# Rework of the kernel's opening phase (first modulation column on the tensor engine, weight halves and loads reordered), with the operand ring of the down projection split into three pools

A Trainium2 kernel in Tile, reviewed for correctness before it was run.

## The reference

~~~python
import jax, jax.numpy as jnp
from jax import lax
import numpy as np
D_MODEL = 1024
BATCH = 1
SEQ = 1024
DEPTH = 1
CHUNK = 64
EPS = 1e-6
N_BRANCH = 2
CONV_DIM = D_MODEL
CONV_WIDTH = 3
SSM_EXPAND = 2
D_SSM = SSM_EXPAND * D_MODEL
SSM_HEAD_DIM = 64
SSM_HEADS = D_SSM // SSM_HEAD_DIM
SSM_GROUPS = 8
SSM_STATE = 128
SSM_CONV_WIDTH = 4
SSM_CONV_DIM = D_SSM + 2 * SSM_GROUPS * SSM_STATE
DT_MIN = 1e-3
DT_MAX = 1e-1
D_FF = 4 * D_MODEL
N_MOD = 6
kernel_name = "hybrid_shortconv_ssd_gated_trunk"
def proj_sizes():
    return (N_BRANCH * D_MODEL,
            CONV_DIM, CONV_DIM, CONV_DIM,
            D_SSM,
            SSM_CONV_DIM,
            SSM_HEADS)
def rms_norm(x, w):
    xf = x.astype(jnp.float32)
    y = xf * lax.rsqrt(jnp.mean(xf * xf, axis=-1, keepdims=True) + EPS)
    return (y * w.astype(jnp.float32)).astype(x.dtype)
def causal_depthwise_conv(x, w):
    k = w.shape[0]
    return lax.conv_general_dilated(
        x, w[:, None, :].astype(x.dtype), window_strides=(1,), padding=((k - 1, 0),),
        dimension_numbers=('NWC', 'WIO', 'NWC'), feature_group_count=x.shape[-1])
def ssd_scan(x, a, b, c):
    bsz, seqlen, h, p = x.shape
    g, n = b.shape[-2:]
    r = h // g
    nc = seqlen // CHUNK
    def to_chunks(t):
        return jnp.moveaxis(t.reshape(bsz, nc, CHUNK, *t.shape[2:]), 1, 0)
    xs = (to_chunks(x.reshape(bsz, seqlen, g, r, p)),
          to_chunks(a.reshape(bsz, seqlen, g, r)),
          to_chunks(b), to_chunks(c))
    tril = jnp.tril(jnp.ones((CHUNK, CHUNK), dtype=bool))[None, :, :, None, None]
    def step(state, inp):
        xq, aq, bq, cq = inp
        a_cum = jnp.cumsum(aq, axis=1)
        seg = a_cum[:, :, None] - a_cum[:, None, :]
        decay = jnp.exp(jnp.where(tril, seg, -jnp.inf))
        scores = jnp.einsum('btgn,bsgn->btsg', cq, bq)
        y_diag = jnp.einsum('btsg,btsgr,bsgrp->btgrp', scores, decay, xq)
        y_off = jnp.einsum('btgn,bgrpn->btgrp', cq, state) * jnp.exp(a_cum)[..., None]
        to_end = jnp.exp(a_cum[:, -1:] - a_cum)
        new_state = (state * jnp.exp(a_cum[:, -1])[..., None, None]
                     + jnp.einsum('bsgn,bsgr,bsgrp->bgrpn', bq, to_end, xq))
        return new_state, y_diag + y_off
    state0 = jnp.zeros((bsz, g, r, p, n), jnp.float32)
    _, y = lax.scan(step, state0, xs)
    return jnp.moveaxis(y, 0, 1).reshape(bsz, seqlen, h, p)
def mixer_sublayer(u, w_in, conv_w, ssm_conv_w, ssm_conv_b, dt_bias, a_log, d_skip,
                   ssm_norm_w, w_conv_out, w_ssm_out, w_o):
    bsz, seqlen, _ = u.shape
    proj = u @ w_in
    split_at = [int(v) for v in np.cumsum(proj_sizes())[:-1]]
    gl, cb, cc, cx, z, xbc, dt = jnp.split(proj, split_at, axis=-1)
    y_conv = cb * causal_depthwise_conv(cc * cx, conv_w)
    p_conv = y_conv @ w_conv_out
    xbc = jax.nn.silu(causal_depthwise_conv(xbc, ssm_conv_w) + ssm_conv_b.astype(xbc.dtype))
    xbc = xbc.astype(jnp.float32)
    xs, bs, cs = jnp.split(xbc, [D_SSM, D_SSM + SSM_GROUPS * SSM_STATE], axis=-1)
    xs = xs.reshape(bsz, seqlen, SSM_HEADS, SSM_HEAD_DIM)
    bs = bs.reshape(bsz, seqlen, SSM_GROUPS, SSM_STATE)
    cs = cs.reshape(bsz, seqlen, SSM_GROUPS, SSM_STATE)
    dt = jax.nn.softplus(dt.astype(jnp.float32) + dt_bias.astype(jnp.float32))
    a = -jnp.exp(a_log.astype(jnp.float32))
    y = ssd_scan(xs * dt[..., None], dt * a, bs, cs)
    y = y + d_skip.astype(jnp.float32)[:, None] * xs
    y = y.reshape(bsz, seqlen, D_SSM) * jax.nn.silu(z.astype(jnp.float32))
    yg = y.reshape(bsz, seqlen, SSM_GROUPS, D_SSM // SSM_GROUPS)
    yg = yg * lax.rsqrt(jnp.mean(yg * yg, axis=-1, keepdims=True) + EPS)
    y = (yg.reshape(bsz, seqlen, D_SSM) * ssm_norm_w.astype(jnp.float32)).astype(u.dtype)
    p_ssm = y @ w_ssm_out
    g_conv, g_ssm = jnp.split(jax.nn.sigmoid(gl), 2, axis=-1)
    merged = g_conv * p_conv + g_ssm * p_ssm
    return merged @ w_o
def setup_inputs(seed: int = 0) -> dict:
    key = jax.random.key(seed)
    ks = jax.random.split(key, 24)
    d_proj = sum(proj_sizes())
    f32 = jnp.float32
    def nrm(k, shape, scale):
        return jax.random.normal(k, shape, f32) * scale
    dt0 = jnp.exp(jax.random.uniform(ks[10], (DEPTH, SSM_HEADS), f32,
                                     np.log(DT_MIN), np.log(DT_MAX)))
    dt_bias = dt0 + jnp.log(-jnp.expm1(-dt0))
    return {
        "x": nrm(ks[0], (BATCH, SEQ, D_MODEL), 1.0),
        "c": nrm(ks[1], (BATCH, D_MODEL), 1.0),
        "w_ada": nrm(ks[2], (DEPTH, D_MODEL, N_MOD * D_MODEL), 0.5 * D_MODEL ** -0.5),
        "b_ada": nrm(ks[3], (DEPTH, N_MOD * D_MODEL), 0.02),
        "ln1": 1.0 + nrm(ks[4], (DEPTH, D_MODEL), 0.1),
        "ln2": 1.0 + nrm(ks[5], (DEPTH, D_MODEL), 0.1),
        "w_in": nrm(ks[6], (DEPTH, D_MODEL, d_proj), D_MODEL ** -0.5),
        "conv_w": nrm(ks[7], (DEPTH, CONV_WIDTH, CONV_DIM), CONV_WIDTH ** -0.5),
        "ssm_conv_w": nrm(ks[8], (DEPTH, SSM_CONV_WIDTH, SSM_CONV_DIM), SSM_CONV_WIDTH ** -0.5),
        "ssm_conv_b": nrm(ks[9], (DEPTH, SSM_CONV_DIM), 0.01),
        "dt_bias": dt_bias,
        "a_log": jnp.log(jax.random.uniform(ks[11], (DEPTH, SSM_HEADS), f32, 1.0, 16.0)),
        "d_skip": 1.0 + nrm(ks[12], (DEPTH, SSM_HEADS), 0.1),
        "ssm_norm_w": 1.0 + nrm(ks[13], (DEPTH, D_SSM), 0.1),
        "w_conv_out": nrm(ks[14], (DEPTH, CONV_DIM, D_MODEL), CONV_DIM ** -0.5),
        "w_ssm_out": nrm(ks[15], (DEPTH, D_SSM, D_MODEL), D_SSM ** -0.5),
        "w_o": nrm(ks[16], (DEPTH, D_MODEL, D_MODEL), D_MODEL ** -0.5),
        "w_up": nrm(ks[17], (DEPTH, D_MODEL, D_FF), D_MODEL ** -0.5),
        "w_down": nrm(ks[18], (DEPTH, D_FF, D_MODEL), D_FF ** -0.5),
        "final_norm": 1.0 + nrm(ks[19], (D_MODEL,), 0.1),
    }
def reference(x, c, w_ada, b_ada, ln1, ln2, w_in, conv_w, ssm_conv_w, ssm_conv_b,
              dt_bias, a_log, d_skip, ssm_norm_w, w_conv_out, w_ssm_out, w_o,
              w_up, w_down, final_norm):
    bsz = x.shape[0]
    c_act = jax.nn.silu(c)
    for i in range(DEPTH):
        mod = (c_act @ w_ada[i] + b_ada[i]).reshape(bsz, N_MOD, D_MODEL)[:, :, None, :]
        shift1, scale1, gate1 = mod[:, 0], mod[:, 1], mod[:, 2]
        shift2, scale2, gate2 = mod[:, 3], mod[:, 4], mod[:, 5]
        u = rms_norm(x, ln1[i]) * (1.0 + scale1) + shift1
        mix = mixer_sublayer(u, w_in[i], conv_w[i], ssm_conv_w[i], ssm_conv_b[i], dt_bias[i],
                             a_log[i], d_skip[i], ssm_norm_w[i], w_conv_out[i],
                             w_ssm_out[i], w_o[i])
        x = x + gate1 * mix
        u2 = rms_norm(x, ln2[i]) * (1.0 + scale2) + shift2
        hid = jnp.square(jax.nn.relu(u2 @ w_up[i]))
        x = x + gate2 * (hid @ w_down[i])
    return rms_norm(x, final_norm)
_drawn_inputs = setup_inputs
def setup_inputs(seed=0):
    import zlib
    import numpy as np
    out = dict(_drawn_inputs(seed))
    spreads = {}
    factors = {'ssm_conv_b': 8.0, 'd_skip': 7.332, 'ssm_norm_w': 3.407}
    for name, (base, spread) in spreads.items():
        noise = np.random.default_rng([zlib.crc32(name.encode()), seed]).standard_normal(out[name].shape)
        drawn = base * np.exp(spread * noise) if base else spread * noise
        out[name] = __import__('jax').numpy.asarray(drawn.astype(out[name].dtype))
    for name, factor in factors.items():
        out[name] = (out[name] * factor).astype(out[name].dtype)
    return out
~~~

## The kernel before

This version passed the check below.

Parts that the change does not touch are left out, as marked.

~~~python
import contextlib
import concourse.bass as bass
import concourse.tile as tile
from concourse import mybir
from concourse.masks import make_identity, make_upper_triangular
F32 = mybir.dt.float32
F32R = mybir.dt.float32r
I32 = mybir.dt.int32
AF = mybir.ActivationFunctionType
ALU = mybir.AluOpType
PSUM = bass.MemoryType.PSUM
DRAM = bass.MemoryType.DRAM
P = 128
T = 1024
H = 512
KT = 8
NH = 32
NG = 8
NC_ = 8
EPS = 1e-6
RSQRT_SEED = 0x5F3759DF
NYE = 4
PARTS = ((0, 512, (1, 4, 6)), (512, 256, (1, 3, 4, 6)), (768, 256, (2, 5)))
LN1, LN2, FNORM = 0, 8, 16
CONVW = 24
SCW = CONVW + 24
SCB = SCW + 128
SNW = SCB + 32
BADA = SNW + 16
DSK = BADA + 48
NPAR = DSK + 16
def hybrid_trunk(tc, xT, par, hrows, crow, wada1, wada2, win, wdt, wco, wso, wo, wup, wdt_, wdn, out):
    nc = tc.nc
    pe, act, dve, pool, sp = nc.tensor, nc.scalar, nc.vector, nc.gpsimd, nc.sync
    def tt(o, a, b, op, eng=dve):
        return eng.tensor_tensor(out=o, in0=a, in1=b, op=op)
    def stt(o, a, s, b, op0, op1):
        return dve.scalar_tensor_tensor(out=o, in0=a, scalar=s, in1=b, op0=op0, op1=op1)
    def tsc(o, a, s1, s2, op0, op1, eng=dve):
        return eng.tensor_scalar(out=o, in0=a, scalar1=s1, scalar2=s2, op0=op0, op1=op1)
    hs = [slice(0, H), slice(H, T)]
    cp = tc.alloc_tile_pool(name="const", bufs=1)
    wp = tc.alloc_tile_pool(name="weights", bufs=4)
    dp = tc.alloc_tile_pool(name="scratch", bufs=1, space=DRAM)
    cp2 = tc.alloc_tile_pool(name="const2", bufs=1, side="right")
    mm = tc.alloc_tile_pool(name="mm", bufs=4, space=PSUM)
    prm = cp.tile([P, NPAR], F32, name="prm")
    ident = cp.tile([P, P], F32, name="ident")
    tri = cp.tile([P, P], F32, name="tri")
    ones = cp.tile([P, P], F32, name="ones")
    onec = cp.tile([P, P], F32R, name="onec")
    mcol = cp.tile([P, 48], F32, name="mcol")
    s1c = cp.tile([P, 8], F32, name="s1c")
    s2c = cp.tile([P, 8], F32, name="s2c")
    g1c = cp.tile([P, 8], F32, name="g1c")
    cp.tile([P, 24], F32, name="lpad")
    dcs = cp2.tile([P, 64], F32, name="dc")
    rp = tc.alloc_tile_pool(name="rpad", bufs=1, side="right")
    rp.tile([P, 24], F32, name="rpad")
    gl_d = dp.tile([16, P, T], F32, name="gl_d")
    y_d = dp.tile([16, P, T], F32, name="y_d")
    at_d = dp.tile([8, P, T], F32, name="at_d")
    s_d = dp.tile([8, P, T], F32, name="s_d")
    ac_d = dp.tile([NH, T], F32, name="ac_d")
    ssq_d = dp.tile([NG, T], F32, name="ssq_d")
    rst_d = dp.tile([NG, T], F32, name="rst_d")
    x1_d = dp.tile([8, P, T], F32, name="x1_d")
    hid_d = dp.tile([8, P, T], F32, name="hid_d")
    op_d = dp.tile([3, 4, P, 7, H], F32, name="op_d")
    z_d = dp.tile([16, P, T], F32, name="z_d")
    yc_d = dp.tile([8, P, T], F32, name="yc_d")
    def load_raw(src):
        raw = wp.tile([P, T], F32, name="wraw", bufs=3)
        sp.dma_start(raw, src)
        return raw
    def load_w(src, raw=None, eng=dve):
        if raw is None:
            raw = load_raw(src)
        hi = wp.tile([P, T], F32R, name="whi")
        act.copy(hi, raw)
        lo = wp.tile([P, T], F32R, name="wlo")
        tt(lo, raw, hi.bitcast(F32), ALU.subtract, eng=eng)
        return hi, lo
    def split(hi, lo, src):
        act.copy(hi, src)
        tt(lo, src, hi.bitcast(F32), ALU.subtract)
    def shift_split(hi, lo, src, col):
        act.activation(hi, src, AF.Identity, bias=col)
        return stt(lo, src, col, hi.bitcast(F32), ALU.add, ALU.subtract)
    last_mm = [None]
    def mm3(outs, wh, wl, xh, xl, start, stop):
        for o, h_, l_ in zip(outs, xh, xl):
            pe.matmul(o, lhsT=wh, rhs=h_, start=start, stop=False)
            pe.matmul(o, lhsT=wh, rhs=l_, start=False, stop=False)
        for o, h_ in zip(outs, xh):
            last_mm[0] = pe.matmul(o, lhsT=wl, rhs=h_, start=False, stop=stop)
    def proj(w, xh, xl, nk=KT, base=0, halves=(0, 1), width=H):
        wh, wl = w
        ps = [mm.tile([P, H], F32, name="mm")[:, :width] for _ in halves]
# ... lines 100 to 113 left out
    def strassen_pair(tp_, w0, w1, X, evac, keep=True):
        a, b, c, d = [mm.tile([P, H], F32, name="mm") for _ in range(4)]
# ... lines 116 to 123 left out
        def wsplit(src, n=T):
            hi = wp.tile([P, T], F32R, name="whi")[:, :n]
            act.copy(hi, src)
            lo = wp.tile([P, T], F32R, name="wlo")[:, :n]
# ... lines 128 to 130 left out
        s12 = tp_.tile([P, T], F32, name="s12", bufs=1)
        s34 = tp_.tile([P, T], F32, name="s34", bufs=1)
# ... lines 133 to 139 left out
        cu, cq = [tp_.tile([P, H], F32, name=n) for n in ("cu", "cq")]
# ... lines 141 to 152 left out
        cy = tp_.tile([P, H], F32, name="cy") if keep else cq
# ... lines 154 to 158 left out
    def rsqrt_eps(tp, src, scale, shape, tag):
        if shape[1] <= 8:
            n = shape[1]
            a = tp.tile([P, 32], F32, name=tag)
            m, r, t = a[:, 0:n], a[:, n:2 * n], a[:, 2 * n:3 * n]
        else:
            m, r, t = [tp.tile(shape, F32, name=tag + i) for i in "mrt"]
# ... lines 166 to 173 left out
    class Stats:
# ... lines 175 to 177 left out
        def cols(self, sq, first, last):
            if first:
                self.st = self.pp.tile([P, H], F32, name="st")
# ... lines 181 to 183 left out
        def add(self, src):
            n, self.n = self.n, self.n + 1
            acc = self.nsum and n == 0
            s_ = self.tp.tile([P, H], F32, name="sacc" if acc else f"ssq{self.tag}", bufs=2)[:, :self.w]
# ... lines 188 to 196 left out
            if n == 7:
# ... lines 198 to 200 left out
                dg = self.tp.tile([P, 4, P], F32, name="sdg", bufs=1)[:, 0:nb, :]
                self.dg = tt(dg, ident.unsqueeze(1).broadcast_to([P, nb, P]), r.unsqueeze(2).broadcast_to([P, nb, P]), ALU.mult)
                self.rb = self.pp.tile([P, H], F32, name="st")[:, :self.w]
                pe.matmul(self.rb, lhsT=ones, rhs=dg.rearrange("p j t -> p (j t)"), start=True, stop=True)
    d0 = tc.alloc_tile_pool(name="dtc", bufs=1, side="right")
    dt_t = d0.tile([P, NC_, NH], F32, name="dt_t")
    de_t = d0.tile([P, NC_, NH], F32, name="de_t")
    acum = d0.tile([P, NC_, NH], F32, name="acum")
    edec = d0.tile([P, NC_, NH], F32, name="edec")
    hw = d0.tile([P, 128], F32, name="hw")
    hb = d0.tile([P, 64], F32, name="hb")[:, 0:32]
    z2 = d0.tile([P, NC_ * NH], F32, name="z2")
    up = tc.alloc_tile_pool(name="u", bufs=1, side="right")
    uh = [[up.tile([P, H], F32R, name=f"uh{k}{h}") for h in (0, 1)] for k in range(KT)]
    ul = [[up.tile([P, H], F32R, name=f"ul{k}{h}") for h in (0, 1)] for k in range(KT)]
    cbp = tc.alloc_tile_pool(name="cbp", bufs=1)
    glp = tc.alloc_tile_pool(name="glp", bufs=2)
    xk = {k: tc.alloc_tile_pool(name=f"xk{k}", bufs=1) for k in (3, 2, 1, 0)}
    p0x = tc.alloc_tile_pool(name="p0x", bufs=1)
    p0w = tc.alloc_tile_pool(name="p0w", bufs=4)
    p0 = tc.alloc_tile_pool(name="p0", bufs=2)
    ps0 = tc.alloc_tile_pool(name="ps0", bufs=2, space=PSUM)
    cb = cbp.tile([P, T], F32, name="cb")
    ct = glp.tile([P, T], F32, name="ct", tag="glt")
    dve.memset(ones, 1.0)
    dve.tensor_copy(onec, ones)
    make_identity(nc, ident)
    make_upper_triangular(nc, tri, val=1.0, diag=True)
    crw = glp.tile([1, T], F32, name="crw", tag="glt")
    block = nc.cur_bb.bb.instructions
    head = len(block)
    sp.dma_start(crw, crow)
    sp.dma_start(prm, par)
    rows_c = [mm.tile([P, H], F32, name="mm") for _ in (0, 1)]
    wps = mm.tile([P, H], F32, name="mm")
    def warm(n):
        for _ in range(n):
            pe.matmul(wps[:, 0:P], lhsT=ones, rhs=ones, start=True, stop=True)
    warm(3)
    for h in (0, 1):
        pe.matmul(rows_c[h], lhsT=ones[0:1, :], rhs=crw[:, hs[h]], start=True, stop=True)
    xt = [[xk[k % 4].tile([P, H], F32, name=f"x{k}{h}") for h in (0, 1)] for k in range(KT)]
    wa = {}
    def load_x(h):
        for k in range(KT):
            sp.dma_start(xt[k][h], xT[k, :, hs[h]])
    def load_ada(j):
        for q in (1, 0):
            wa[j, q] = p0.tile([P, T], F32, name="wada", bufs=4)
            sp.dma_start(wa[j, q], wada1[j, :, q])
    whs, wls, raws = [], [], []
    def load_f(f):
        raws.append(load_raw(win[f]))
        pl, nh, nl, n = (wp, "whi", "wlo", None) if f < 4 else (p0w, "whx", "wlx", None)
        whs.append(pl.tile([P, T], F32R, name=nh, bufs=n))
        wls.append(pl.tile([P, T], F32R, name=nl, bufs=n))
    def halves_of(f):
        act.copy(whs[f], raws[f])
        act.mul(wls[f], raws[f], -1.0)
        pool.dma_start(wls[f], win[f], accum_op=ALU.add)
    def gemv(w_, o):
        return dve.tensor_tensor_reduce(out=w_, in0=w_, in1=cb, scale=0.5, scalar=prm[:, BADA + o:BADA + o + 1],
                                        op0=ALU.mult, op1=ALU.add, accum_out=mcol[:, o:o + 1])
    load_x(0)
    load_ada(0)
    for f in range(3):
        load_f(f)
    load_ada(1)
    for f in range(3, 6):
        load_f(f)
    load_ada(2)
    accs = {}
    def square(h, k):
        sq = p0.tile([P, H], F32, name="ssq" if k else "sacc", bufs=2 if k else 1)
        act.activation(sq, xt[k][h], AF.Square)
        if k:
            tt(accs[h], accs[h], sq, ALU.add)
        else:
            accs[h] = sq
    st = ps0.tile([P, H], F32, name="st")
    def sums(h):
        for j in range(4):
            pe.matmul(st[:, 4 * h + j:4 * h + j + 1], lhsT=accs[h][:, j * P:j * P + P], rhs=ones[:, 0:1],
                      start=h == j == 0, stop=True, skip_group_check=True)
    def root(h):
        r = rsqrt_eps(p0, st[:, 4 * h:4 * h + 4], 1.0 / T, [P, 4], "nst")
        dg = p0.tile([P, 4, P], F32, name="sdg", tag="ssq", bufs=2)
        tt(dg, ident.unsqueeze(1).broadcast_to([P, 4, P]), r.unsqueeze(2).broadcast_to([P, 4, P]), ALU.mult)
        return dg
    def spread(dg):
        ps = ps0.tile([P, H], F32, name="st")
        pe.matmul(ps, lhsT=ones, rhs=dg.rearrange("p j t -> p (j t)"), start=True, stop=True)
        return ps
    def keep_rb(ps):
        rb = p0x.tile([P, H], F32, name=f"rb{len(rbs)}")
        act.copy(rb, ps)
        rbs.append(rb)
    def scale_col(j):
        gemv(wa[j, 1], 8 + j)
        stt(s1c[:, j:j + 1], mcol[:, 8 + j:9 + j], 1.0, prm[:, LN1 + j:LN1 + j + 1], ALU.add, ALU.mult)
    def scaled(j, h, rb=None):
        x_ = xt[j][h]
        stt(x_, x_, s1c[:, j:j + 1], rbs[h] if rb is None else rb, ALU.mult, ALU.mult)
    def shift_hi(j, h):
        act.activation(uh[j][h], xt[j][h], AF.Identity, bias=mcol[:, j:j + 1])
    def shift_lo(j, h):
        return stt(ul[j][h], xt[j][h], mcol[:, j:j + 1], uh[j][h].bitcast(F32), ALU.add, ALU.subtract)
    sps = {}
    def part(js, fs, h, kinds=(0, 1, 2)):
        for f in fs:
            if (f, h) not in sps:
                pl, nm = (mm, "mm") if (f < 4) == (h == 0) else (ps0, "sx" if f % 4 < 2 else "st")
                sps[f, h] = pl.tile([P, H], F32, name=nm)
        for j in js:
            for f in fs:
                for i in kinds:
                    w_, v_ = ((whs, uh), (whs, ul), (wls, uh))[i]
                    pe.matmul(sps[f, h], lhsT=w_[f][:, j * P:j * P + P], rhs=v_[j][h], start=j == i == 0,
                              stop=j == KT - 1 and i == 2, skip_group_check=True)
    def gl_half(f, h):
        t = glp.tile([P, T], F32, name="glt")
        for i in (0, 1):
            act.activation(t[:, hs[i]], sps[f + i, h], AF.Tanh, scale=0.5)
            act.dma_start(gl_d[f + i][:, hs[h]], t[:, hs[i]])
    rbs = []
    warm(9)
    for k in range(KT):
        square(0, k)
    for h in (0, 1):
        act.activation(ct[:, hs[h]], rows_c[h], AF.Tanh, scale=0.5)
        stt(cb[:, hs[h]], ct[:, hs[h]], 1.0, rows_c[h], ALU.add, ALU.mult)
    sums(0)
    warm(8)
    halves_of(0)
    dg = root(0)
    ps = spread(dg)
    halves_of(1)
    warm(10)
    scale_col(0)
    scaled(0, 0, ps)
    keep_rb(ps)
    gemv(wa[0, 0], 0)
    shift_hi(0, 0)
    halves_of(2)
    halves_of(3)
    for j in range(1, KT):
        scale_col(j)
        shift_lo(j - 1, 0)
        if j == 1:
            for i in (0, 1):
                part((0,), range(4), 0, (i,))
        scaled(j, 0)
        gemv(wa[j, 0], j)
        shift_hi(j, 0)
        if j == 1:
            load_ada(3)
            load_x(1)
            halves_of(4)
        if j == 2:
            load_ada(4)
            load_f(6)
            load_f(7)
            part((1,), range(4), 0, (0, 1))
            part((0, 1), range(4), 0, (2,))
            halves_of(5)
        if j == 3:
            load_ada(5)
            part((2,), range(4), 0)
            part((0, 1, 2), (4, 5), 0, (0, 1))
            square(1, 0)
            square(1, 1)
            halves_of(6)
        if j == 4:
            load_ada(6)
            part((3,), range(4), 0)
            part((3,), (4, 5), 0, (0, 1))
            part((0, 1, 2, 3), (4, 5), 0, (2,))
            for k in (2, 3, 4):
                square(1, k)
            halves_of(7)
            part((0, 1, 2, 3), (6,), 0, (0, 1))
        if j == 5:
            load_ada(7)
            part((4,), range(6), 0)
            part((4,), (6,), 0, (0, 1))
            for k in (5, 6, 7):
                square(1, k)
            part((0, 1, 2, 3, 4), (6,), 0, (2,))
            sums(1)
        if j == 6:
            part((5,), range(7), 0)
            dg = root(1)
        if j == 7:
            keep_rb(spread(dg))
            part((6,), range(7), 0)
            part(range(7), (7,), 0)
    shift_lo(7, 0)
    part((7,), range(8), 0)
    scaled(0, 1)
    for j in range(KT):
        shift_hi(j, 1)
        if j < KT - 1:
            scaled(j + 1, 1)
        rdy = shift_lo(j, 1)
        if j < 4:
            gl_half(2 * j, 0)
        part((j,), range(4, 8), 1)
    for f in (0, 2):
        for f_ in (f, f + 1):
            part(range(KT), (f_,), 1)
    last_of = {}
    pinned = {e_.engine for e_ in (pe, act, dve, sp)}
    for i_ in block[head:]:
        if i_.engine in pinned:
            if i_.engine in last_of:
                tc.add_manual_dep(i_, last_of[i_.engine].name, mybir.DependencyInfo(
# ... lines 417 to 420 left out
    p0.release()
    p0w.release()
    p0x.release()
    tks, X = [], {n: [] for n in ("11", "21", "22", "T1", "T2", "T3", "T4")}
    dc1 = dcs[:, 8:12]
    tt(dc1, mcol[:, 4:8], mcol[:, 0:4], ALU.subtract)
    for k in range(4):
        tks.append(tc.alloc_tile_pool(name=f"tk{k}", bufs=1, side="right", reuse_waits="tile"))
        with tc.issue_after(rdy.ins):
            ts4 = tops_of(xt[k] + xt[k + 4], mcol[:, 4 + k:5 + k], dc1[:, k:k + 1])
        for i, t in enumerate(ts4):
            o = [tks[-1].tile([P, H], F32R, name=f"t{i}{j}") for j in (0, 1)]
            split(*o, t)
            X[f"T{i + 1}"].append(o)
        X["11"].append([uh[k][0], ul[k][0]])
        X["21"].append([uh[k + 4][0], ul[k + 4][0]])
        X["22"].append([uh[k + 4][1], ul[k + 4][1]])
        xk[k].release()
    p0d = tc.alloc_tile_pool(name="p0d", bufs=1, reuse_waits="tile")
    wdr = p0d.tile([P, KT, NH], F32, name="wdr")
    sp.dma_start(wdr, wdt)
    wd = p0d.tile([P, KT, 2 * NH], F32R, name="wd")
    act.copy(wd[:, :, 0:NH], wdr)
    tt(wd[:, :, NH:2 * NH], wdr, wd[:, :, 0:NH].bitcast(F32), ALU.subtract)
    dtT = p0d.tile([2 * NH, T], F32, name="dtT", tag="dact")
    for h in (0, 1):
        ps = ps0.tile([P, H], F32, name="st")
# ... lines 448 to 451 left out
    sel = p0d.tile([2 * NH, NH], F32, name="sel")
    tt(sel, ident[:2 * NH, 0:NH], ident[:2 * NH, NH:2 * NH], ALU.add)
    ps = ps0.tile([P, H], F32, name="st")
# ... lines 455 to 460 left out
    pe1 = tc.alloc_tile_pool(name="pe1", bufs=2, reuse_waits="tile")
    gem = iter(range(32))
    def gemvs(n):
        for _, i in zip(range(n), gem):
            w_ = pe1.tile([P, T + 32], F32, name="wv", bufs=1)[:, 0:T]
# ... lines 466 to 469 left out
    def dt_chain():
        dc_ = pe1.tile([P, T + 32], F32, name="wv", bufs=1)
# ... lines 472 to 493 left out
    for f in range(8, 16, 2):
        ts_ = [glp.tile([P, T], F32, name="glt") for _ in (0, 1)]
# ... lines 496 to 504 left out
    for g in range(NG):
        ts_ = [glp.tile([P, T], F32, name="glt") for _ in (0, 1)]
# ... lines 507 to 521 left out
    for f0 in range(0, NYE, 2):
        ys_ = []
        for f in (f0, f0 + 1):
            y = glp.tile([P, T], F32, name="glt")
            v = pe1.tile([P, T + 32], F32, name="wv", bufs=1)
# ... lines 527 to 546 left out
    p0e = tc.alloc_tile_pool(name="p0e", bufs=1, reuse_waits="tile")
    ps1 = tc.alloc_tile_pool(name="ps1", bufs=2, space=PSUM)
    with tc.issue_after(last_mm[0].ins):
        strict = p0e.tile([P, P], F32, name="strict")
        tsc(strict, tri, -1.0, 1.0, ALU.mult, ALU.add)
        ps = ps1.tile([P, H], F32, name="st")
        pe.matmul(ps[:, :C2], lhsT=tri, rhs=z2, start=True, stop=True)
        act.copy(acum.rearrange("p c h -> p (c h)"), ps[:, :C2])
        ps = ps1.tile([P, H], F32, name="st")
        pe.matmul(ps[:, :C2], lhsT=strict, rhs=z2, start=True, stop=True)
        pe.matmul(ps[:, C2:2 * C2], lhsT=ones, rhs=z2, start=True, stop=True)
        v = p0e.tile([P, C2], F32, name="v")
# ... lines 559 to 561 left out
        acT = p0e.tile([NH, T], F32, name="acT", tag="dact")
        for h in (0, 1):
            ps = ps1.tile([P, H], F32, name="st")
# ... lines 565 to 572 left out
    p2g = [tc.alloc_tile_pool(name=f"p2g{i}", bufs=1, reuse_waits="tile") for i in (0, 1)]
    p2 = tc.alloc_tile_pool(name="p2", bufs=2, reuse_waits="tile")
    p2t = tc.alloc_tile_pool(name="p2t", bufs=2, reuse_waits="tile")
    pcf = tc.alloc_tile_pool(name="pcf", bufs=2, reuse_waits="tile")
    psA = tc.alloc_tile_pool(name="psA", bufs=2, space=PSUM)
    psB = tc.alloc_tile_pool(name="psB", bufs=1, space=PSUM)
    psC = tc.alloc_tile_pool(name="psC", bufs=1, space=PSUM)
    def xbc_tile(win_i, ci, dst):
        ps = proj(load_w(win[win_i]), uh, ul)
        raw = p2t.tile([P, T + 3], F32, name="raw")
# ... lines 583 to 585 left out
        a = p2t.tile([P, T], F32, name="cacc")
# ... lines 587 to 592 left out
    def proj_group(g):
        pg = p2g[g % 2]
        xs = pg.tile([P, 2, T], F32, name="xs")
        bf = pg.tile([P, T], F32, name="bf")
        cf = pg.tile([P, T], F32, name="cf")
# ... lines 598 to 603 left out
    def ssd_group(g, xs, bf, cf, prev):
        state = None
        for c in range(NC_):
            cs = slice(c * P, c * P + P)
            acb = p2.tile([P, 4, P], F32, name="acb")
            sp.dma_start(acb, ac_d[4 * g:4 * g + 4, cs].partition_broadcast(P))
            A = psA.tile([P, 512], F32, name="A")
# ... lines 611 to 614 left out
            smk = p2.tile([P, P], F32, name="smk")
            tt(smk, A[:, 0:P], tri, ALU.mult)
            xd = p2.tile([P, 4, 64], F32, name="xd")
            xq = A[:, 128:384].rearrange("p (r k) -> p r k", r=4)
            tt(xd, xq, dt_t[:, c, 4 * g:4 * g + 4].unsqueeze(2).broadcast_to([P, 4, 64]), ALU.mult)
            if c < NC_ - 1:
                bt = p2.tile([P, P], F32, name="bt")
                act.copy(bt, A[:, 384:512])
                xe = p2.tile([P, 4, 64], F32, name="xe")
                tt(xe, xq, de_t[:, c, 4 * g:4 * g + 4].unsqueeze(2).broadcast_to([P, 4, 64]), ALU.mult)
            seg = p2.tile([P, 4, P], F32, name="seg")
# ... lines 626 to 630 left out
            Bk = psB.tile([P, 512], F32, name="B")
# ... lines 632 to 636 left out
            if c > 0:
# ... lines 638 to 641 left out
                ebc = p2.tile([P, 2, P], F32, name="ebc")
                for q in (0, 1):
                    act.activation(ebc[64 * q:64 * q + 64], acb[64 * q:64 * q + 64, q::2, :], AF.Exp)
                t1 = p2.tile([P, 2, P], F32, name="t1")
# ... lines 646 to 653 left out
            if c < NC_ - 1:
                C = psC.tile([P, H], F32, name="C")[:, 0:256]
                last = pe.matmul(C, lhsT=bt, rhs=xe.rearrange("p r k -> p (r k)"), start=True, stop=True)
                ns = p2.tile([P, 4, 64], F32, name="state")
# ... lines 658 to 666 left out
            if c == 5:
                zs = [p2.tile([P, T], F32, name="zs") for _ in (0, 1)]
# ... lines 669 to 677 left out
    def finish(prev, last):
# ... lines 679 to 682 left out
        for h in (0, 1):
            sqh, sql = [p2.tile([P, H], F32R, name=n, bufs=1) for n in ("sqh", "sql")]
            split(sqh, sql, zs[0][:, hs[h]])
            row = p2.tile([1, H], F32, name="row", bufs=1)
            ps = psC.tile([P, H], F32, name="C")
# ... lines 688 to 692 left out
    def rstd(i):
        sq = p2.tile([32, P], F32, name="sq", bufs=1)
# ... lines 695 to 698 left out
    def conv_tile(f):
        ccs = pcf.tile([P, T], F32, name="ccs")
        v = pcf.tile([P, T + 2], F32, name="vv")
# ... lines 702 to 730 left out
    yy = tc.alloc_tile_pool(name="yy", bufs=8, side="right", reuse_waits="tile")
    yc = []
    for f in range(8):
        ccs = pcf.tile([P, T], F32, name="ccs")
        sp.dma_start(ccs, yc_d[f])
        y = yy.tile([P, 2, T], F32R, name="ys")
# ... lines 737 to 741 left out
    gp = tc.alloc_tile_pool(name="gp", bufs=3, side="right", reuse_waits="tile")
    gen = ssd_group(NG - 1, *cur, prev)
    prev = None
    for f in range(8):
        drive(gen)
        gt = gp.tile([P, T], F32, name="gt")
# ... lines 748 to 753 left out
    p4 = tc.alloc_tile_pool(name="p4", bufs=2, side="right", reuse_waits="tile")
# ... lines 755 to 757 left out
    for b in range(4):
        yh, yl = [], []
        for k in range(4):
            kk = 4 * b + k
            if k % 2 == 0:
                rb_ = p4.tile([P, T], F32, name="rb", bufs=1)
                sp.dma_start(rb_, rst_d[kk // 2].partition_broadcast(P))
            yr = p4.tile([P, T], F32, name="yr")
            sp.dma_start(yr, y_d[kk])
            stt(yr, yr, prm[:, SNW + kk:SNW + kk + 1], rb_, ALU.mult, ALU.mult)
            ys = yy.tile([P, 2, T], F32R, name="ys")
# ... lines 769 to 771 left out
        if b == 1:
            for p_ in (psC, psB, psA, p2, p2g[1], p2g[0]):
                p_.release()
            sl = tc.alloc_tile_pool(name="slots", bufs=17, reuse_waits="tile")
            p5 = tc.alloc_tile_pool(name="p5", bufs=2, side="right", reuse_waits="tile")
        for f in range(8):
            if f % 2 == 0:
                w = load_w(wso[b, f // 2])
            if b == 0:
# ... lines 781 to 784 left out
                gt = gp.tile([P, T], F32, name="gt")
# ... lines 786 to 790 left out
            if b > 1:
                gt = gp.tile([P, T], F32, name="gt")
                sp.dma_start(gt, gl_d[8 + f])
            if b == 2:
                pc = p5.tile([P, T], F32, name="pc")
                sp.dma_start(pc, at_d[f])
            ps = proj(w, yh, yl, nk=4, base=(f % 2) * 512)
            for h in (0, 1):
                if b == 1:
                    at[f][h] = sl.tile([P, H], F32, name=f"s{h}")
# ... lines 801 to 807 left out
                if b == 3:
# ... lines 809 to 811 left out
                    mh[f][h] = sl.tile([P, H], F32R, name=f"s{h}")
                    ml[f][h] = sl.tile([P, H], F32R, name=f"s{h}")
# ... lines 814 to 819 left out
    xp = tc.alloc_tile_pool(name="x1", bufs=1, side="right", reuse_waits="tile")
    p6 = tc.alloc_tile_pool(name="p6", bufs=2, side="right", reuse_waits="tile")
    tp = tc.alloc_tile_pool(name="tops", bufs=1, reuse_waits="tile")
    pst = tc.alloc_tile_pool(name="pst", bufs=2, space=PSUM)
    x1 = [[None, None] for _ in range(8)]
    u2 = [[None, None] for _ in range(8)]
    for h in (0, 1):
        st = Stats(p6, pst, pool, 7)
        for f in range(8):
            x_ = xp.tile([P, H], F32, name=f"x{f}{h}")
# ... lines 830 to 835 left out
        for k in range(8):
            x_ = x1[k][h]
            stt(x_, x_, s2c[:, k:k + 1], st.rb, ALU.mult, ALU.mult)
            u2[k][h] = [sl.tile([P, H], F32R, name=f"s{h}") for _ in (0, 1)]
# ... lines 840 to 842 left out
    for h in (0, 1):
        for i in range(4):
            ps, = proj(ws[i], u2h, u2l, halves=(h,))
            r = p6.tile([P, H], F32, name="hid0", bufs=3)
            act.activation(r, ps, AF.Relu)
            act.activation(r, r, AF.Square)
            pool.dma_start(hid_d[i, :, hs[h]], r)
    X = {n: [] for n in ("11", "21", "22", "T1", "T2", "T3", "T4")}
    tt(dcs[:, 0:4], mcol[:, 28:32], mcol[:, 24:28], ALU.subtract)
    for k in range(4):
        for i, t in enumerate(tops_of(x1[k] + x1[k + 4], mcol[:, 28 + k:29 + k], dcs[:, k:k + 1])):
            o = [(sl.tile([P, H], F32R, name="s1") if i == 3 else tp.tile([P, H], F32R, name=f"t{i}{k}{j}")) for j in (0, 1)]
            split(*o, t)
            X[f"T{i + 1}"].append(o)
        X["11"].append(u2[k][0])
        X["21"].append(u2[k + 4][0])
        X["22"].append(u2[k + 4][1])
    p6.release()
    xp.release()
    ph = tc.alloc_tile_pool(name="hids", bufs=3, side="right", reuse_waits="tile")
    pe_ = tc.alloc_tile_pool(name="up", bufs=2, side="right", reuse_waits="tile")
    def stage(src):
        hr = ph.tile([P, 2, H], F32, name="hr")
        pool.dma_start(hr, src)
        return hr
    def stage_hid(i):
        return stage(hid_d[i].rearrange("p (h t) -> p h t", h=2))
    ups = [(8 * s + k, 8 * s + k + 4, s, k) for s in range(3) for k in range(4)] + [(28, 29, 3, 4), (30, 31, 3, 6)]
    for i0, i1, s, k in ups:
        hp = pe_.tile([P, 7, H], F32, name="hp")
        def up_evac(i, h, src):
            r = hp[:, 2 * i + h, :]
            act.activation(r, src, AF.Relu)
            act.activation(r, r, AF.Square)
        strassen_pair(pe_, wup[i0], wup[i1], X, up_evac, keep=False)
        if s == 3:
            for i in (0, 1):
                pool.dma_start(hid_d[k + i], hp[:, 2 * i:2 * i + 2, :].rearrange("p h t -> p (h t)"))
            continue
        x11, x12, x21, x22, t1, t2, t4 = [hp[:, i, :] for i in range(7)]
        tt(t1, x12, x11, ALU.subtract)
        tt(x12, x22, x12, ALU.subtract)
        tt(t2, x22, t1, ALU.subtract)
        tt(t4, x21, t2, ALU.subtract)
        st_ = pool.dma_start(op_d[s, k], hp)
        if (s, k) == (2, 2):
            with tc.issue_after(st_.ins):
                hrs = [stage_hid(i) for i in range(2)]
    pe_.release()
    tp.release()
    sl.release()
    op = tc.alloc_tile_pool(name="ops", bufs=5, reuse_waits="tile")
    xp = tc.alloc_tile_pool(name="x2", bufs=1, reuse_waits="tile")
    ds = tc.alloc_tile_pool(name="ds", bufs=4, side="right", reuse_waits="tile")
    x1 = [[xp.tile([P, H], F32, name=f"y{f}{h}") for h in (0, 1)] for f in range(8)]
    cus = [xp.tile([P, H], F32, name=f"c{p}") for p in range(4)]
    def operand(srcs):
        t = op.tile([P, 2, 4, H], F32R, name="op")
        for q, s_ in enumerate(srcs):
            split(t[:, 0, 2 * q:2 * q + 2, :], t[:, 1, 2 * q:2 * q + 2, :], s_())
        return t
    def hid_block(b):
        hh, hl = [], []
        for j in (0, 1):
            t = operand([lambda i=4 * b + 2 * j + q: hrs.pop(0) if hrs else stage_hid(i) for q in (0, 1)])
            for q in (0, 1):
                hh.append([t[:, 0, 2 * q + h, :] for h in (0, 1)])
                hl.append([t[:, 1, 2 * q + h, :] for h in (0, 1)])
        return hh, hl
    def gate(f, h, src):
        stt(x1[f][h], src, mcol[:, 40 + f:41 + f], x1[f][h], ALU.mult, ALU.add)
    hh, hl = hid_block(0)
    for f in range(8):
        if f % 2 == 0:
            w = load_w(wdn[0, f // 2])
        for h in (0, 1):
            sp.dma_start(x1[f][h], x1_d[f, :, hs[h]])
        ps = proj(w, hh, hl, nk=4, base=(f % 2) * 512)
        for h in (0, 1):
            gate(f, h, ps[h])
    def raw_of(s, parts):
        r = ds.tile([P, 2, H], F32, name="dr")
        for i, (f, k) in enumerate(parts):
            sp.dma_start(r[:, i, :], wdt_[s, f, :, hs[k]])
        return [r[:, i, :] for i in range(len(parts))]
    for s in range(3):
        bank, s12 = [None] * 4, [None] * 4
        def piece(n, p):
            f0, f1 = 2 * p, 2 * p + 1
            if n < 2:
                return raw_of(s, [(f0, n)])[0], wdt_[s, f0, :, hs[n]]
            if n == 6:
                return raw_of(s, [(f1, 1)])[0], wdt_[s, f1, :, hs[1]]
            if n == 2:
                a21, a22 = raw_of(s, [(f1, 0), (f1, 1)])
                a11, = raw_of(s, [(f0, 0)])
                s12[p] = ds.tile([P, 2, H], F32, name="s12")
                tt(s12[p][:, 0, :], a21, a22, ALU.add)
                tt(s12[p][:, 1, :], s12[p][:, 0, :], a11, ALU.subtract)
                return s12[p][:, 1, :], None
            if n == 3:
                return s12[p][:, 0, :], None
            v = ds.tile([P, H], F32, name="s34", bufs=3)
# ... lines 946 to 952 left out
        for n, blk in enumerate((0, 2, 5, 4, 3, 1, 6)):
            t = operand([lambda q=q: stage(op_d[s, 2 * q:2 * q + 2, :, blk, :].rearrange("k p t -> p k t")) for q in (0, 1)])
            first = n in (0, 2, 3, 5)
            for q in (0, 1):
                wh = wp.tile([P, T], F32R, name="whi")
                wl = wp.tile([P, T], F32R, name="wlo")
                for i in (0, 1):
                    val, src = piece(n, 2 * q + i)
                    act.copy(wh[:, hs[i]], val)
                    if src is None:
                        tt(wl[:, hs[i]], val, wh[:, hs[i]].bitcast(F32), ALU.subtract)
                    else:
                        act.mul(wl[:, hs[i]], val, -1.0)
                        pool.dma_start(wl[:, hs[i]], src, accum_op=ALU.add)
                for i in (0, 1):
                    p = 2 * q + i
                    if first:
                        bank[p] = mm.tile([P, H], F32, name="mm")
                    o = bank[p]
                    for k in range(4):
                        c_ = slice(i * H + k * P, i * H + k * P + P)
                        for j, (l_, r_) in enumerate(((wh, 0), (wh, 1), (wl, 0))):
                            pe.matmul(o, lhsT=l_[:, c_], rhs=t[:, r_, k, :], start=first and k == j == 0,
                                      stop=k == 3 and j == 2, skip_group_check=True)
                    if n == 0 and s == 0:
                        act.copy(cus[p], o)
                    elif n in (0, 2):
                        tt(cus[p], o, cus[p], ALU.add)
                    else:
                        gate(2 * p + (n in (3, 5, 6)), int(n in (3, 4, 5)), o)
    for p in range(4):
# ... lines 984 to 986 left out
    p7 = tc.alloc_tile_pool(name="p7", bufs=2, side="right", reuse_waits="tile")
    hh, hl = hid_block(1)
    ws = [load_w(wdn[1, i]) for i in range(4)]
    for t0, tw, onpool in PARTS:
        h, o = t0 // H, t0 % H
        win_ = slice(o, o + tw)
        st = Stats(p7, pst, pool, 6, width=tw)
        xs_ = [x1[f][h][:, win_] for f in range(8)]
        for f in range(8):
            ps, = proj(ws[f // 2], [[v[h][:, win_]] for v in hh], [[v[h][:, win_]] for v in hl],
                       nk=4, base=(f % 2) * 512, halves=(0,), width=tw)
            stt(xs_[f], ps, mcol[:, 40 + f:41 + f], xs_[f], ALU.mult, ALU.add)
            st.add(xs_[f])
            if f in onpool:
                act.mul(xs_[f], xs_[f], prm[:, FNORM + f:FNORM + f + 1])
        rbs_ = p7.tile([P, H], F32, name="ut")[:, :tw]
        act.copy(rbs_, st.rb)
        for f in range(8):
            if f in onpool:
                tt(xs_[f], xs_[f], rbs_, ALU.mult, eng=pool)
            else:
                stt(xs_[f], xs_[f], prm[:, FNORM + f:FNORM + f + 1], st.rb, ALU.mult, ALU.mult)
            (sp if f % 2 else act).dma_start(out[f, :, t0:t0 + tw], xs_[f])
    for p_ in (pst, xp, op, p7, ph, rp, cp2, mm, dp, wp, cp):
        p_.release()
def kernel(**inputs):
    import numpy as np
    import concourse.bacc as bacc
    from concourse.bass_utils import run_bass_kernel_spmd
    a = {k: np.asarray(v) for k, v in inputs.items()}
    D = 1024
    def cols(v):
        v = np.asarray(v)
        return v.reshape(-1, P).T
    def tiles(w, kt=KT):
        k, f = w.shape
        return np.ascontiguousarray(w.reshape(k // P, P, f // P, P).transpose(2, 1, 0, 3)).reshape(f // P, P, k)
    def kblocks(w):
        k, f = w.shape
        r = w.reshape(k // 512, 4, P, f // 256, 2, P)
        return np.ascontiguousarray(r.transpose(0, 3, 2, 4, 1, 5)).reshape(k // 512, f // 256, P, 1024)
    x = a["x"][0]
    wada = a["w_ada"][0]
    bada = a["b_ada"][0]
    w_in = a["w_in"][0]
    par = np.concatenate([
        cols(a["ln1"][0]), cols(a["ln2"][0]), cols(a["final_norm"]),
        a["conv_w"][0].reshape(3, 8, P).transpose(2, 1, 0).reshape(P, 24),
        a["ssm_conv_w"][0].reshape(4, 32, P).transpose(2, 1, 0).reshape(P, 128),
        cols(a["ssm_conv_b"][0]), cols(a["ssm_norm_w"][0]), cols(bada),
        cols(np.repeat(a["d_skip"][0], 64)),
    ], axis=1)
    order = [w_in[:, 0:2048]]
    for f in range(8):
        for base in (3072, 4096, 2048):
            order.append(w_in[:, base + 128 * f:base + 128 * f + 128])
    for g in range(8):
        order.append(w_in[:, 7168 + 256 * g:7168 + 256 * g + 256])
        order.append(w_in[:, 9216 + 128 * g:9216 + 128 * g + 128])
        order.append(w_in[:, 10240 + 128 * g:10240 + 128 * g + 128])
        order.append(w_in[:, 5120 + 256 * g:5120 + 256 * g + 256])
    adaT = wada.T.reshape(6, 8, P, D)
    arrays = {
        "xT": x.T.reshape(8, P, T),
        "par": par,
        "hrows": np.stack([a["dt_bias"][0], a["a_log"][0]]),
        "crow": a["c"],
        "wada1": adaT[0:2].transpose(1, 2, 0, 3),
        "wada2": adaT[2:].reshape(32, P, D),
        "win": tiles(np.concatenate(order, axis=1)),
        "wdt": w_in[:, 11264:].reshape(8, P, 32).transpose(1, 0, 2),
        "wco": tiles(a["w_conv_out"][0]),
        "wso": kblocks(a["w_ssm_out"][0]),
        "wo": tiles(a["w_o"][0]),
        "wup": tiles(a["w_up"][0]),
        "wdt_": np.stack([tiles(a["w_down"][0][1024 * i:1024 * i + 1024]) for i in range(3)]),
        "wdn": kblocks(a["w_down"][0][3072:]),
    }
    arrays = {f"in_{k}": np.ascontiguousarray(v) for k, v in arrays.items()}
    nc = bacc.Bacc("TRN2", target_bir_lowering=False, num_devices=1, dynamic_dma_scratch_size=4096)
    aps = [nc.dram_tensor(k, v.shape, mybir.dt.from_np(v.dtype), kind="ExternalInput").ap() for k, v in arrays.items()]
    out = nc.dram_tensor("out_T", (8, P, T), F32, kind="ExternalOutput").ap()
    with tile.TileContext(nc, schedule_with_timeline_sim=True) as tc:
        hybrid_trunk(tc, *aps, out)
    r = run_bass_kernel_spmd(nc, [arrays], core_ids=[0])
    o = r.results[0]["out_T"]
    return np.ascontiguousarray(o.reshape(D, T).T).reshape(1, T, D)
~~~

## The change

The change shortens the start of the kernel. The first scale and shift columns now come from small tensor-engine matmuls against a column form of c, so the first projection matmuls need not wait for two vector-engine GEMVs. The low halves of six weight tiles are computed on the vector engine, later weight tiles load through the GpSimd queue, and the matmuls of the first tiles start earlier. In the down projection the operand ring is split into three pools placed after the residual tiles, and a third hidden tile is prefetched.

~~~diff
--- before.py
+++ after.py
@@ -1,5 +1,6 @@
 import contextlib
+import itertools
 import concourse.bass as bass
 import concourse.tile as tile
 from concourse import mybir
 from concourse.masks import make_identity, make_upper_triangular
@@ -27,10 +28,11 @@
 SCB = SCW + 128
 SNW = SCB + 32
 BADA = SNW + 16
 DSK = BADA + 48
-NPAR = DSK + 16
-def hybrid_trunk(tc, xT, par, hrows, crow, wada1, wada2, win, wdt, wco, wso, wo, wup, wdt_, wdn, out):
+CCOL = DSK + 16
+NPAR = CCOL + 8
+def hybrid_trunk(tc, xT, par, hrows, crow, wada1, wadak, wada2, win, wdt, wco, wso, wo, wup, wdt_, wdn, out):
     nc = tc.nc
     pe, act, dve, pool, sp = nc.tensor, nc.scalar, nc.vector, nc.gpsimd, nc.sync
     def tt(o, a, b, op, eng=dve):
         return eng.tensor_tensor(out=o, in0=a, in1=b, op=op)
@@ -52,9 +54,9 @@
     mcol = cp.tile([P, 48], F32, name="mcol")
     s1c = cp.tile([P, 8], F32, name="s1c")
     s2c = cp.tile([P, 8], F32, name="s2c")
     g1c = cp.tile([P, 8], F32, name="g1c")
-    cp.tile([P, 24], F32, name="lpad")
+    cc, ccol = [cp.tile([P, 8], F32, name=n) for n in ("cc", "ccol")]
     dcs = cp2.tile([P, 64], F32, name="dc")
     rp = tc.alloc_tile_pool(name="rpad", bufs=1, side="right")
     rp.tile([P, 24], F32, name="rpad")
     gl_d = dp.tile([16, P, T], F32, name="gl_d")
@@ -249,35 +251,47 @@
             wa[j, q] = p0.tile([P, T], F32, name="wada", bufs=4)
             sp.dma_start(wa[j, q], wada1[j, :, q])
     whs, wls, raws = [], [], []
     def load_f(f):
-        raws.append(load_raw(win[f]))
+        raws.append(wp.tile([P, T], F32, name="wraw", bufs=3))
+        (sp if f < 3 else pool).dma_start(raws[f], win[f])
         pl, nh, nl, n = (wp, "whi", "wlo", None) if f < 4 else (p0w, "whx", "wlx", None)
         whs.append(pl.tile([P, T], F32R, name=nh, bufs=n))
         wls.append(pl.tile([P, T], F32R, name=nl, bufs=n))
-    def halves_of(f):
+    def high(f):
         act.copy(whs[f], raws[f])
+    def low(f):
+        tt(wls[f], raws[f], whs[f].bitcast(F32), ALU.subtract)
+    def low_by_dma(f):
         act.mul(wls[f], raws[f], -1.0)
         pool.dma_start(wls[f], win[f], accum_op=ALU.add)
     def gemv(w_, o):
         return dve.tensor_tensor_reduce(out=w_, in0=w_, in1=cb, scale=0.5, scalar=prm[:, BADA + o:BADA + o + 1],
                                         op0=ALU.mult, op1=ALU.add, accum_out=mcol[:, o:o + 1])
     load_x(0)
-    load_ada(0)
+    wk = []
+    for q in (1, 0):
+        wk.append(p0w.tile([P, T], F32, name=f"wk{q}", tag="whx"))
+        sp.dma_start(wk[-1], wadak[:, q])
     for f in range(3):
         load_f(f)
     load_ada(1)
-    for f in range(3, 6):
-        load_f(f)
     load_ada(2)
+    load_x(1)
+    def first_col(n):
+        for k in range(KT):
+            pe.matmul(cps[:, n:n + 1], lhsT=wk[n][:, k * P:k * P + P], rhs=ccol[:, k:k + 1], start=k == n == 0,
+                      stop=k == KT - 1, skip_group_check=True)
     accs = {}
     def square(h, k):
         sq = p0.tile([P, H], F32, name="ssq" if k else "sacc", bufs=2 if k else 1)
         act.activation(sq, xt[k][h], AF.Square)
         if k:
             tt(accs[h], accs[h], sq, ALU.add)
         else:
             accs[h] = sq
+    def scale_of(j):
+        stt(s1c[:, j:j + 1], mcol[:, 8 + j:9 + j], 1.0, prm[:, LN1 + j:LN1 + j + 1], ALU.add, ALU.mult)
     st = ps0.tile([P, H], F32, name="st")
     def sums(h):
         for j in range(4):
             pe.matmul(st[:, 4 * h + j:4 * h + j + 1], lhsT=accs[h][:, j * P:j * P + P], rhs=ones[:, 0:1],
@@ -296,9 +310,9 @@
         act.copy(rb, ps)
         rbs.append(rb)
     def scale_col(j):
         gemv(wa[j, 1], 8 + j)
-        stt(s1c[:, j:j + 1], mcol[:, 8 + j:9 + j], 1.0, prm[:, LN1 + j:LN1 + j + 1], ALU.add, ALU.mult)
+        scale_of(j)
     def scaled(j, h, rb=None):
         x_ = xt[j][h]
         stt(x_, x_, s1c[:, j:j + 1], rbs[h] if rb is None else rb, ALU.mult, ALU.mult)
     def shift_hi(j, h):
@@ -323,73 +337,98 @@
             act.activation(t[:, hs[i]], sps[f + i, h], AF.Tanh, scale=0.5)
             act.dma_start(gl_d[f + i][:, hs[h]], t[:, hs[i]])
     rbs = []
     warm(9)
+    act.activation(cc, prm[:, CCOL:CCOL + 8], AF.Tanh, scale=0.5)
+    stt(ccol, cc, 1.0, prm[:, CCOL:CCOL + 8], ALU.add, ALU.mult)
+    cps = mm.tile([P, H], F32, name="mm")
     for k in range(KT):
         square(0, k)
+    first_col(0)
     for h in (0, 1):
         act.activation(ct[:, hs[h]], rows_c[h], AF.Tanh, scale=0.5)
         stt(cb[:, hs[h]], ct[:, hs[h]], 1.0, rows_c[h], ALU.add, ALU.mult)
     sums(0)
+    first_col(1)
+    high(0)
+    high(1)
+    dg = root(0)
+    for n, o in ((0, 8), (1, 0)):
+        stt(mcol[:, o:o + 1], cps[:, n:n + 1], 0.5, prm[:, BADA + o:BADA + o + 1], ALU.mult, ALU.add)
+    scale_of(0)
+    ps = spread(dg)
     warm(8)
-    halves_of(0)
-    dg = root(0)
-    ps = spread(dg)
-    halves_of(1)
-    warm(10)
-    scale_col(0)
+    low(0)
     scaled(0, 0, ps)
+    shift_hi(0, 0)
     keep_rb(ps)
-    gemv(wa[0, 0], 0)
-    shift_hi(0, 0)
-    halves_of(2)
-    halves_of(3)
+    high(2)
+    load_f(3)
+    low(1)
+    load_f(4)
+    for i in (0, 1, 2):
+        part((0,), (0, 1), 0, (i,))
+    part((0,), (2,), 0, (0, 1))
     for j in range(1, KT):
         scale_col(j)
         shift_lo(j - 1, 0)
-        if j == 1:
-            for i in (0, 1):
-                part((0,), range(4), 0, (i,))
         scaled(j, 0)
         gemv(wa[j, 0], j)
+        if j == 1:
+            load_ada(3)
+            high(3)
+            part((0,), (3,), 0, (0, 1))
+            low(2)
+            part((0,), (2,), 0, (2,))
+            load_f(5)
         shift_hi(j, 0)
         if j == 1:
-            load_ada(3)
-            load_x(1)
-            halves_of(4)
+            high(4)
         if j == 2:
             load_ada(4)
+            part((1,), range(3), 0)
+            part((1,), (3,), 0, (0, 1))
+            low(3)
+            part((0, 1), (3,), 0, (2,))
+            part((0, 1), (4,), 0, (0, 1))
             load_f(6)
-            load_f(7)
-            part((1,), range(4), 0, (0, 1))
-            part((0, 1), range(4), 0, (2,))
-            halves_of(5)
+            high(5)
         if j == 3:
             load_ada(5)
             part((2,), range(4), 0)
-            part((0, 1, 2), (4, 5), 0, (0, 1))
+            part((2,), (4,), 0, (0, 1))
+            low(4)
+            part((0, 1, 2), (4,), 0, (2,))
+            part((0, 1, 2), (5,), 0, (0, 1))
+            load_f(7)
+            high(6)
+            low_by_dma(6)
             square(1, 0)
             square(1, 1)
-            halves_of(6)
         if j == 4:
             load_ada(6)
-            part((3,), range(4), 0)
-            part((3,), (4, 5), 0, (0, 1))
-            part((0, 1, 2, 3), (4, 5), 0, (2,))
-            for k in (2, 3, 4):
+            part((3,), range(5), 0)
+            part((3,), (5,), 0, (0, 1))
+            low(5)
+            part((0, 1, 2, 3), (5,), 0, (2,))
+            high(7)
+            low_by_dma(7)
+            for k in (2, 3):
                 square(1, k)
-            halves_of(7)
             part((0, 1, 2, 3), (6,), 0, (0, 1))
         if j == 5:
             load_ada(7)
             part((4,), range(6), 0)
             part((4,), (6,), 0, (0, 1))
-            for k in (5, 6, 7):
+            for k in (4, 5):
                 square(1, k)
-            part((0, 1, 2, 3, 4), (6,), 0, (2,))
+        if j == 6:
+            part((5,), range(6), 0)
+            part((5,), (6,), 0, (0, 1))
+            for k in (6, 7):
+                square(1, k)
             sums(1)
-        if j == 6:
-            part((5,), range(7), 0)
+            part((0, 1, 2, 3, 4, 5), (6,), 0, (2,))
             dg = root(1)
         if j == 7:
             keep_rb(spread(dg))
             part((6,), range(7), 0)
@@ -886,19 +925,20 @@
         tt(t4, x21, t2, ALU.subtract)
         st_ = pool.dma_start(op_d[s, k], hp)
         if (s, k) == (2, 2):
             with tc.issue_after(st_.ins):
-                hrs = [stage_hid(i) for i in range(2)]
+                hrs = [stage_hid(i) for i in range(3)]
     pe_.release()
     tp.release()
     sl.release()
-    op = tc.alloc_tile_pool(name="ops", bufs=5, reuse_waits="tile")
     xp = tc.alloc_tile_pool(name="x2", bufs=1, reuse_waits="tile")
+    ops = [tc.alloc_tile_pool(name=f"ops{i}", bufs=n, reuse_waits="tile") for i, n in enumerate((2, 2, 1))]
+    ring = itertools.cycle((1, 1, 2, 0, 0))
     ds = tc.alloc_tile_pool(name="ds", bufs=4, side="right", reuse_waits="tile")
     x1 = [[xp.tile([P, H], F32, name=f"y{f}{h}") for h in (0, 1)] for f in range(8)]
     cus = [xp.tile([P, H], F32, name=f"c{p}") for p in range(4)]
     def operand(srcs):
-        t = op.tile([P, 2, 4, H], F32R, name="op")
+        t = ops[next(ring)].tile([P, 2, 4, H], F32R, name="op")
         for q, s_ in enumerate(srcs):
             split(t[:, 0, 2 * q:2 * q + 2, :], t[:, 1, 2 * q:2 * q + 2, :], s_())
         return t
     def hid_block(b):
@@ -1006,9 +1046,9 @@
                 tt(xs_[f], xs_[f], rbs_, ALU.mult, eng=pool)
             else:
                 stt(xs_[f], xs_[f], prm[:, FNORM + f:FNORM + f + 1], st.rb, ALU.mult, ALU.mult)
             (sp if f % 2 else act).dma_start(out[f, :, t0:t0 + tw], xs_[f])
-    for p_ in (pst, xp, op, p7, ph, rp, cp2, mm, dp, wp, cp):
+    for p_ in (pst, *reversed(ops), xp, p7, ph, rp, cp2, mm, dp, wp, cp):
         p_.release()
 def kernel(**inputs):
     import numpy as np
     import concourse.bacc as bacc
@@ -1033,9 +1073,9 @@
         cols(a["ln1"][0]), cols(a["ln2"][0]), cols(a["final_norm"]),
         a["conv_w"][0].reshape(3, 8, P).transpose(2, 1, 0).reshape(P, 24),
         a["ssm_conv_w"][0].reshape(4, 32, P).transpose(2, 1, 0).reshape(P, 128),
         cols(a["ssm_conv_b"][0]), cols(a["ssm_norm_w"][0]), cols(bada),
-        cols(np.repeat(a["d_skip"][0], 64)),
+        cols(np.repeat(a["d_skip"][0], 64)), cols(a["c"]),
     ], axis=1)
     order = [w_in[:, 0:2048]]
     for f in range(8):
         for base in (3072, 4096, 2048):
@@ -1051,8 +1091,9 @@
         "par": par,
         "hrows": np.stack([a["dt_bias"][0], a["a_log"][0]]),
         "crow": a["c"],
         "wada1": adaT[0:2].transpose(1, 2, 0, 3),
+        "wadak": np.stack([wada[:, 1024 * q:1024 * q + P].reshape(8, P, P) for q in (0, 1)]).transpose(2, 0, 1, 3).reshape(P, 2, D),
         "wada2": adaT[2:].reshape(32, P, D),
         "win": tiles(np.concatenate(order, axis=1)),
         "wdt": w_in[:, 11264:].reshape(8, P, 32).transpose(1, 0, 2),
         "wco": tiles(a["w_conv_out"][0]),
~~~

## The check

The check is the build for the chip, then a run in the instruction-level simulator with its race detector on. The run must end, and the outputs must be finite and agree with the reference within bounds. The ways it can end:

A. it passes
B. a data race: two accesses to the same memory (SBUF, PSUM or DRAM) that nothing orders, a PSUM bank conflict among them
C. a semaphore race: a wait that different increments can meet, or an increment or clear that is not ordered with a wait and can change what the wait sees
D. deadlock or hang: instructions wait on each other for ever, whether the build finds the cycle, the simulator stops, or the run times out
E. NaN or inf turns up in an output or on the way
F. wrong values: finite, but they differ from the reference by more than the check allows
G. a read of memory that was never written or still holds another tile's data, or an access out of bounds
H. the build refuses the kernel: no space, an operand or instruction that the hardware rules do not allow, or a check of the builder such as low-precision accumulation
I. the chip stops the program with an error

## The review, before the run

**Order of writes and reads in the opening (least trusted).** Tile derives dependencies from the order in which the code issues accesses, so each operand of `part` must be written above the call.

- `part` picks its operands from `((whs, uh), (whs, ul), (wls, uh))[i]`, so kind 1 reads `ul[j][h]`.
- The new code runs `for i in (0, 1, 2): part((0,), (0, 1), 0, (i,))` and then `part((0,), (2,), 0, (0, 1))` before the `for j in range(1, KT)` loop.
- These calls read `uh[0][0]`, `ul[0][0]`, `whs[0..2]` and `wls[0..1]`.
- `shift_hi(0, 0)`, `high(0)` to `high(2)`, `low(0)` and `low(1)` all stand above them.
- The only writer of `ul[0][0]` is `shift_lo(0, 0)`. It is issued as `shift_lo(j - 1, 0)` at j = 1, below these calls.
- In the old code the kind-1 matmuls followed that line inside the loop.

Three matmuls (f = 0, 1, 2 with kind 1) therefore read a tile that nothing has written. No read-after-write edge can exist. The later `stt` gets only a write-after-read edge, and the pinning of PE and DVE to program order does not supply the missing order.

`ul` lies in pool `u` on the right side, above `cp2`, `rp` and `d0`, and nothing used those bytes earlier. The read meets never-written memory, which the simulator holds as NaN, unless the builder stops at a tile that has no slot yet. If it ran on, `sps[0..2, 0]` would carry NaN into `gl_d`.

**Other `part` calls.** f = 3 at j = 1 and every later call follow the matching `shift_lo`. For each f the three kinds over j = 0..7 add up exactly once. `start` falls on j = i = 0, which is issued first for each f.

**First modulation column.**
- `wadak` becomes [p, q, k, m], so `wk[n][:, k*P:...]` is `wada[128k+p, 1024q+m]`. This matches `ccol[:, k]` from `cols(a["c"])`.
- `ccol` is 2·silu(c), and the 0.5 in the `stt` restores it.
- `wk[0]` is q = 1 and goes to `mcol` column 8; `wk[1]` goes to column 0. Both are correct.
- In `cps` only k = n = 0 has `start`. Column 1 finds its bits cleared, so its first matmul overwrites, which is the Trainium skill's PSUM rule for two groups in one bank.

**Slots.**
- `mm`: `wps`, two `rows_c` and `cps` fill four slots. All have their last use above `sps[2,0]` and `sps[3,0]`.
- `st`: the order sums, spread, `sps[6,0]`, spread, `sps[7,0]` is unchanged.
- `whx`: two `wk` plus f = 4, 5 fill four; f = 6, 7 reuse the `wk` slots after `first_col`.
- `wraw`: f = 3 to 7 each follow the `low` that frees their slot (f = 0 to 4).
- `wada`: j = 1, 2 fill four, and each later `load_ada` follows both GEMVs of the column it replaces.

**Space and arguments.** `prm` grows by 32 bytes and `cc` and `ccol` take 64, which equals the 96-byte `lpad`. The order of `arrays` matches the new signature.

**Down projection.** The ring (1, 1, 2, 0, 0) over pools of 2, 2 and 1 buffers reuses the slot of five calls earlier, as `bufs=5` did. Calls 23 and 24 use pool 0's two slots. The release `*reversed(ops), xp` is last-in-first-out. Three `hrs` fit `hids` with `bufs=3`, and the pops give hidden tiles 0, 1 and 2 in order, with tile 3 staged next.

**Races and numerics.** Every other access is to tracked tiles. `low` computes raw minus high directly, which is at least as exact as the accumulate DMA.

Chances: A 4%, B 2%, C 1%, D 5%, E 16%, F 2%, G 57%, H 12%, I 1%.

Forecast: G.

## The result

The version read memory that it had not written, or went out of bounds.

~~~text
RuntimeError: Attempt to read data for sbuf tensor ul00_126 (id: 41) accessed memory that's uninitialized
~~~

## The repair

A later version passed the same check. Against the failing version:

~~~diff
--- before.py
+++ after.py
@@ -359,24 +359,25 @@
     warm(8)
     low(0)
     scaled(0, 0, ps)
     shift_hi(0, 0)
     keep_rb(ps)
     high(2)
     load_f(3)
     low(1)
     load_f(4)
-    for i in (0, 1, 2):
-        part((0,), (0, 1), 0, (i,))
-    part((0,), (2,), 0, (0, 1))
     for j in range(1, KT):
         scale_col(j)
         shift_lo(j - 1, 0)
+        if j == 1:
+            for i in (0, 1, 2):
+                part((0,), (0, 1), 0, (i,))
+            part((0,), (2,), 0, (0, 1))
         scaled(j, 0)
         gemv(wa[j, 0], j)
         if j == 1:
             load_ada(3)
             high(3)
             part((0,), (3,), 0, (0, 1))
             low(2)
             part((0,), (2,), 0, (2,))
             load_f(5)
~~~

## Which parts matter

Each of these was run through the same check:

- only the part of the repair at lines 368 to 370 (from `for i in (0, 1, 2):`) of the failing version: read memory that it had not written, or went out of bounds ("RuntimeError: Attempt to read data for psum tensor mm_369 (id: 8) accessed memory that's potentially conflicting with /   - mm_188 (line 236, ")
- only the part of the repair at lines 374 to 374 (from `scaled(j, 0)`) of the failing version: read memory that it had not written, or went out of bounds, as before

## Why

**The fault.** The failing version issues these lines before the `for j in range(1, KT)` loop:

`for i in (0, 1, 2):`
`    part((0,), (0, 1), 0, (i,))`
`part((0,), (2,), 0, (0, 1))`

Inside `part`, kind 1 selects `(whs, ul)`, so with `js = (0,)` and `h = 0` the moving operand is `ul[0][0]`. The name comes from `name=f"ul{k}{h}"`, which is `ul00`, the tensor in the tool's message.

The only writer of `ul[0][0]` is `shift_lo(0, 0)`. It is issued as `shift_lo(j - 1, 0)` on the trip j = 1, after the three lines. Three matmuls therefore read the tile before any write to it has been issued: f = 0 and f = 1 on the pass i = 1, and f = 2 in the last call.

Dependencies are derived from accesses in the order in which the code issues them. A read with no earlier write has no producer to wait for. The later `stt` in `shift_lo` can at most be ordered behind the read. The bytes had not been written by anything else either, so the simulator stopped with "Attempt to read data for sbuf tensor ul00_126 (id: 41) accessed memory that's uninitialized".

The other operands are in order. `shift_hi(0, 0)`, `high(0)` to `high(2)`, `low(0)` and `low(1)` all stand above the three lines. In the version before the change, the kind-1 matmuls of f = 0 to 3 for column 0 stood under `if j == 1:` after `shift_lo(j - 1, 0)`.

**The repair.** It moves the three lines unchanged to the trip j = 1, directly after `shift_lo(j - 1, 0)`. The write of `ul[0][0]` now precedes all three reads in code order, so the dependency exists. This cures the fault. The matmuls are the same and none is dropped.

**The parts.**
- Adding the block in the loop while the early lines stay fails as before, because the early reads are still there.
- Removing the early lines without adding the block gets past `ul00` but stops on PSUM: "Attempt to read data for psum tensor mm_369 (id: 8) accessed memory that's potentially conflicting with", followed by `mm_188 (line 236, `.

The second message follows from the flags. `part` sets `start=j == i == 0`. With the early calls gone, f = 0, 1 and 2 never get their j = 0, i = 0 matmul, so nothing opens those accumulation groups. The first such matmul in code order is `part((0,), (2,), 0, (2,))`, which would accumulate into a reused slot of pool `mm`. Counting from the hunk headers, line 236 is `rows_c`, an earlier holder of `mm` slots. By the Trainium skill's page "PSUM — Partial Sum Buffer", a matmul without the opening flag adds wherever the written bit is still set.

Both halves of the move are needed, and the repair contains nothing else.

**Not settled.** The messages do not say which of the three matmuls read `ul00` first in the simulator, nor which `sps` entry is `mm_369`. Code order points to f = 0 and to `sps[2, 0]`.

## On a chip

It would do harm on a chip: the three matmuls would multiply whatever bytes lay at `ul[0][0]` into `sps[0, 0]`, `sps[1, 0]` and `sps[2, 0]`, and the low-half term of column 0 would never be added for those three tiles. How large the error would be depends on the leftover bytes. This rests on the code; no run on a chip is shown.

## The review in hindsight

The review was right. What decided it was resolving the kinds in `part` to actual tiles, "kind 1 reads `ul[j][h]`", then listing the writer of every operand and finding that "The only writer of `ul[0][0]` is `shift_lo(0, 0)`", issued below the calls. It also counted the three matmuls and named the tile that the tool later named.

It left open two things that the run answered. The builder did not stop at the tile, and the simulator refused the read itself. The remark that `sps[0..2, 0]` would carry NaN into `gl_d` was conditional on the run going on, and no run shows that.

## What to carry to other kernels

When work is hoisted out of a loop to start earlier, list every operand of the moved calls, including those chosen by an index or a kind argument, and find the line that writes each one. If the writer stays in the loop, as with `shift_lo(j - 1, 0)` one trip behind, automatic dependency tracking cannot help, because a read issued before its only write has no producer to wait for. When such calls are moved back, move the one that opens the PSUM accumulation group too: the run with the early calls only deleted failed on a PSUM slot with an earlier holder.
